# A change to a kernel

A Trainium2 kernel in Tile for eight cores. Each change is traced through the code before it is run; then its result is given, and at the end why.

## The inputs

From the reference program:

~~~python
D_MODEL = 1024
BATCH = 1
SEQ = 1024
DEPTH = 1
CHUNK = 64
D_MIX = D_MODEL
D_ATTN = D_MIX // 2
D_SSM = D_MIX - D_ATTN
HEAD_DIM = 64
N_Q_HEADS = D_ATTN // HEAD_DIM
N_KV_HEADS = 2
GQA_GROUP = N_Q_HEADS // N_KV_HEADS
D_KV = N_KV_HEADS * HEAD_DIM
WINDOW = 128
WINDOW_CHUNKS = WINDOW // CHUNK
SSM_GROUP_CH = 16
N_SSM_GROUPS = D_SSM // SSM_GROUP_CH
SSM_STATE = 64
D_IN_PROJ = D_ATTN + 2 * D_KV + D_SSM
D_FF = 2816
EPS = 1e-6
DT_MIN = 1e-3
DT_MAX = 1e-1
kernel_name = "hymba_swa_sink_s5_macaron"
~~~

The reference program's inputs, by name, type and shape, before any split over the cores:

~~~text
x: bfloat16 [1, 1024, 1024]
ff1_norm: bfloat16 [1, 1024]
ff1_w_gate: bfloat16 [1, 1024, 2816]
ff1_w_up: bfloat16 [1, 1024, 2816]
ff1_w_down: bfloat16 [1, 2816, 1024]
mix_norm: bfloat16 [1, 1024]
w_in: bfloat16 [1, 1024, 1280]
sink: bfloat16 [1, 8]
a_re: bfloat16 [1, 32, 64]
a_im: bfloat16 [1, 32, 64]
b_re: bfloat16 [1, 32, 64, 16]
b_im: bfloat16 [1, 32, 64, 16]
c_re: bfloat16 [1, 32, 16, 64]
c_im: bfloat16 [1, 32, 16, 64]
d_skip: bfloat16 [1, 512]
log_dt: bfloat16 [1, 32]
w_glu: bfloat16 [1, 512, 512]
b_glu: bfloat16 [1, 512]
attn_out_norm: bfloat16 [1, 512]
ssm_out_norm: bfloat16 [1, 512]
w_out: bfloat16 [1, 1024, 1024]
ff2_norm: bfloat16 [1, 1024]
ff2_w_gate: bfloat16 [1, 1024, 2816]
ff2_w_up: bfloat16 [1, 1024, 2816]
ff2_w_down: bfloat16 [1, 2816, 1024]
final_norm: bfloat16 [1024]
~~~

## The kernel

This version passes the check below. Parts that the changes do not touch are left out, as marked.

~~~python
import math
import numpy as np
import concourse.bass as bass
import concourse.tile as tile
from concourse import mybir
from concourse.kernels.custom_comms.operand import DstId, remote_transfer
from concourse.libnrt import (
    PhysicalAddress,
    TRN2_NUM_CORES_PER_NODE,
    get_dma_mask_from_physical,
    logical_to_physical_core_id,
)
F32 = mybir.dt.float32
BF16 = mybir.dt.bfloat16
ALU = mybir.AluOpType
ACT = mybir.ActivationFunctionType
AX = mybir.AxisListType
GROUPS = [list(range(8))]
EPS = 1e-6
D = 1024
KT = 8
NM = 11
DEPTH = 4
MAGIC = 12582912.0
TWO_PI = 6.2831845
NODE = TRN2_NUM_CORES_PER_NODE
SLOT_ALIKE = all(
# ... lines 28 to 67 left out
def input_shard_spec():
    g8 = ("core_a", "core_b", "hbm")
    return {
        "ff1_w_gate": (None, None, "hbm"),
        "ff1_w_up": (None, None, "hbm"),
        "ff1_w_down": (None, "hbm", None),
        "ff2_w_gate": (None, None, "hbm"),
        "ff2_w_up": (None, None, "hbm"),
# ... lines 76 to 85 left out
def kernel(tc, ins, outs):
# ... lines 87 to 89 left out
    from contextlib import ExitStack
    bf = ml_dtypes.bfloat16
    V, gp, sp, act = nc.vector, nc.gpsimd, nc.sync, nc.scalar
    ident_np = np.eye(128, dtype=np.float32)
    pe_ = np.arange(128)
    kc = np.arange(128)
    dist = np.abs((pe_ % 64)[:, None] - (kc[None, :] - 64)).astype(np.float32)
    slope = lambda c: 2.0 ** -(2 * c + pe_ // 64 + 1.0)
    bias_np = np.stack([-slope(c)[:, None] * dist for c in range(4)], 1).reshape(128, 512)
    pair_np = (pe_[:, None] % 64 == pe_[None, :] % 64).astype(np.float32)
    tau_np = np.tile(np.concatenate([np.arange(9), np.arange(7, -1, -1), np.arange(128)])[None].astype(np.float32), (128, 1))
    cst_np = np.concatenate([ident_np, bias_np, tau_np, pair_np], 1).astype(bf)
    flag_np = np.zeros((8, 1), np.float32)
    flag_np[0, 0] = -1e30
    c_cst = nc.inline_tensor(cst_np, name="c_cst")
    c_flag = nc.inline_tensor(flag_np, name="c_flag")
    with ExitStack() as es:
        wp = es.enter_context(tc.tile_pool(name="wp", bufs=1))
        cp = es.enter_context(tc.tile_pool(name="cp", bufs=1))
        wk = es.enter_context(tc.tile_pool(name="wk", bufs=1))
        sg_pool = es.enter_context(tc.tile_pool(name="sgp", bufs=2))
        PS = bass.MemoryType.PSUM
        pg_ = es.enter_context(tc.tile_pool(name="pg", bufs=2, space=PS))
        pd_ = es.enter_context(tc.tile_pool(name="pd", bufs=2, space=PS))
        pm_ = es.enter_context(tc.tile_pool(name="pm", bufs=4, space=PS))
        def mbank(shape, dt=F32, name="mb"):
            return pm_.tile(shape, dt, tag="m", name=name)
        def dbank():
            return pd_.tile([128, 512], F32, tag="d", name="db")
        def pt2(name, shape, dt=F32):
            return wk.tile(shape, dt, name=name)
        HF = [slice(0, 64), slice(64, 128)]
        OWN, PRT = HF
        mhalf = cp.tile([128, 1], F32, name="mhalf")
        V.memset(mhalf[:], -0.5)
        mone = cp.tile([128, 2], F32, name="mone")
        V.memset(mone[:], -1.0)
        wact = cp.tile([128, 1], F32, name="wact")
        junk = cp.tile([128, 512], BF16, name="junk")
        V.memset(junk[:], 0.0)
        def warm(n):
            ps = pg_.tile([128, 512], F32, tag="g", name="pw")
            for _ in range(n):
                nc.tensor.matmul(ps[:], junk[:, 0:128], junk[:], start=True, stop=True)
        def gain_bc(nm, src, ld, tag=None):
            t = cp.tile([128, D], BF16, name=nm, tag=tag or nm)
            ld(out=t[:], in_=src.partition_broadcast(128))
            return t
        def gain_half(nm, src, ld):
            t = cp.tile([128, 512], BF16, name=nm)
            for j in range(2):
                ld(out=t[HF[j], :], in_=src[j * 512:(j + 1) * 512].partition_broadcast(64))
            return t
        g1 = gain_bc("g1", ins["ff1_norm"][0], act.dma_start)
        cst = cp.tile([128, 913], BF16, name="cst")
        act.dma_start(out=cst[:], in_=c_cst[:])
        ident = cst[:, 0:128]
        TAU = cst[:, 640:785]
        pid_s = sp.partition_id()
        xin = [cp.tile([128, D], BF16, name="xin%d" % h) for h in range(2)]
        own_t = pid_s * 64
        prt_t = (pid_s // 2) * 128 + ((pid_s + 1) % 2) * 64
        def load_x(h):
            xh = ins["x"][0, 512 * h:512 * (h + 1), :]
            sp.dma_start(out=xin[h][OWN, :], in_=xh[bass.ds(own_t, 64), :])
            sp.dma_start(out=xin[h][PRT, :], in_=xh[bass.ds(prt_t, 64), :])
        xres = [cp.tile([128, 512], BF16, name="xres%d" % h) for h in range(2)]
        def load_xres(h):
            xh = ins["x"][0, 512 * h:512 * (h + 1), :]
            for j in range(2):
                sp.dma_start(out=xres[h][HF[j], :], in_=xh[bass.ds(own_t, 64), j * 512:(j + 1) * 512])
        stg = cp.tile([128, 83], BF16, name="stg")
        cl = cp.tile([32, 2, 128], BF16, name="cl")
        bglr = cp.tile([1, 512], BF16, name="bglr")
        flag = cp.tile([128, 1], F32, name="flag")
        def small_loads():
            gp.dma_start(out=stg[:, 2:4], in_=ins["a_im"][0].rearrange("(q g) p -> (g p) q", g=2))
            for g in range(2):
                gp.dma_start(out=stg[g * 64:(g + 1) * 64, 4:6], in_=ins["log_dt"][0].rearrange("(q g) -> g q", g=2)[g].partition_broadcast(64))
            gp.dma_start(out=stg[:, 0:2], in_=ins["a_re"][0].rearrange("(q g) p -> (g p) q", g=2))
            for k, nm in enumerate(("b_re", "b_im")):
                gp.dma_start(out=stg[:, 6 + 32 * k:38 + 32 * k].rearrange("p (q h) -> p q h", q=2), in_=ins[nm][0].rearrange("(q g) p h -> (g p) q h", g=2))
            yield
            for k, nm in enumerate(("c_re", "c_im")):
                for q in range(2):
                    gp.dma_start(out=cl[q * 16:(q + 1) * 16, k, :].rearrange("h (g p) -> h g p", g=2), in_=ins[nm][0, 2 * q:2 * q + 2].rearrange("g h p -> h g p"))
            for h in range(2):
                gp.dma_start(out=stg[h * 64:(h + 1) * 64, 70:71], in_=ins["d_skip"][0].rearrange("(c o) -> c o", o=1))
            gp.dma_start(out=stg[:, 71:75], in_=ins["attn_out_norm"][0].rearrange("(k p) -> p k", p=128))
            gp.dma_start(out=stg[:, 75:79], in_=ins["ssm_out_norm"][0].rearrange("(k p) -> p k", p=128))
            for e in range(2):
                gp.dma_start(out=stg[e * 64:(e + 1) * 64, 79:83], in_=ins["sink"][0].rearrange("(c e) -> e c", e=2)[e].partition_broadcast(64))
            gp.dma_start(out=bglr[:], in_=ins["b_glu"][:])
            pid_g = gp.partition_id()
            gp.dma_start(out=flag[:], in_=c_flag[bass.ds(pid_g, 1), :].partition_broadcast(128).rearrange("p a b -> p (a b)"))
            yield
        flight = []
        def paced(out, in_):
            i = sp.dma_start(out=out, in_=in_)
            if len(flight) >= DEPTH:
                tc.add_manual_dep(
                    i.ins, flight[-DEPTH].ins.name,
                    mybir.DependencyInfo(mybir.DependencyClass.Sync, mybir.DependencyReason.DATA),
                    reason="loads in flight")
            flight.append(i)
        def load_gu(wgd, wud):
            gs, us = [], []
            for i in range(6):
                w = 256 if i < 5 else 128
                g = wp.tile([128, KT, w], BF16, tag="ag%d" % i, name="wg%d" % i)
                u = wp.tile([128, KT, w], BF16, tag="au%d" % i, name="wu%d" % i)
                n = 2 if i < 5 else 1
                for t, d in ((g, wgd), (u, wud)):
                    v = d[0, :, i * 256:i * 256 + w].rearrange("(k p) f -> p k f", p=128)
                    for j in range(n):
                        ks = slice(j * KT // n, (j + 1) * KT // n)
                        paced(t[:, ks, :], v[:, ks, :])
                gs.append(g)
                us.append(u)
            return gs, us
        def load_d(wdd):
            ds_ = [wp.tile([128, 2 if i < 5 else 1, D], BF16, tag="ad%d" % i, name="wd%d" % i) for i in range(6)]
            for j in range(2):
                sl = slice(j * 512, (j + 1) * 512)
                for i in range(6):
                    n = 2 if i < 5 else 1
                    paced(ds_[i][:, :, sl], wdd[0, 2 * i * 128:(2 * i + n) * 128, sl].rearrange("(n p) d -> p n d", p=128))
            return ds_
        sl_ = small_loads()
        next(sl_)
        load_x(0)
        load_x(1)
        f1g, f1u = load_gu(ins["ff1_w_gate"], ins["ff1_w_up"])
        for h in range(2):
            load_xres(h)
        f1d = load_d(ins["ff1_w_down"])
        gmix = gain_half("gmix", ins["mix_norm"][0], paced)
        w_in = wp.tile([128, KT, 1280], BF16, name="w_in")
        w_out = wp.tile([128, KT, D], BF16, name="w_out")
        w_glu = wp.tile([128, 4, 512], BF16, name="w_glu")
        def load_k(t, src, lo, hi, step):
            v = src[0, :, lo:hi].rearrange("(k p) f -> p k f", p=128)
            for k in range(0, t.shape[1], step):
                paced(t[:, k:k + step, lo:hi], v[:, k:k + step, :])
        load_k(w_in, ins["w_in"], 768, 1280, 2)
        load_k(w_in, ins["w_in"], 512, 768, 4)
        load_k(w_in, ins["w_in"], 0, 512, 2)
        load_k(w_glu, ins["w_glu"], 0, 512, 2)
        load_k(w_out, ins["w_out"], 0, D, 1)
        def load_f2():
            g2 = gain_half("g2", ins["ff2_norm"][0], paced)
            f2g, f2u = load_gu(ins["ff2_w_gate"], ins["ff2_w_up"])
            f2d = load_d(ins["ff2_w_down"])
            gf = gain_half("gf", ins["final_norm"][:], paced)
            return g2, f2g, f2u, f2d, gf
        ones = cp.tile([128, 1], BF16, name="ones")
        V.memset(ones[:], 1.0 / 512)
        onesr = cp.tile([1, 64], BF16, name="onesr")
        V.memset(onesr[:], 1.0)
        def rstd_of(ss, rows, eps, name):
            e = wk.tile([128, 1], F32, name=name + "_e")
            r = wk.tile([128, 1], F32, name=name + "_r")
            if len(ss) == 2:
                V.scalar_tensor_tensor(e[rows], ss[0], eps, ss[1], ALU.add, ALU.add)
            else:
                V.tensor_scalar(e[rows], ss[0], eps, None, ALU.add)
            gp.tensor_tensor(r[rows], e[rows], mhalf[rows], ALU.pow)
            return r
        def norm_x():
            ss, xs, r = [], [], []
            for h in range(2):
                ss.append(wk.tile([128, 2], F32, name="x%d_ss" % h))
                xs.append(wk.tile([128, D], BF16, tag="xs%d" % h, name="x%d_xs" % h))
                V.scalar_tensor_tensor(xs[h][:, 0:512], xin[h][:, 0:512], 1.0 / D, xin[h][:, 0:512], ALU.mult, ALU.mult, accum_out=ss[h][:, 0:1])
                act.activation(xs[h][:, 512:1024], xin[h][:, 512:1024], ACT.Square, scale=1.0 / 32, accum_out=ss[h][:, 1:2])
                r.append(rstd_of([ss[h][:, 0:1], ss[h][:, 1:2]], slice(0, 128), EPS, "x%d" % h))
            for h in range(2):
                for i in range(2):
                    sl = slice(i * 512, (i + 1) * 512)
                    V.scalar_tensor_tensor(xs[h][:, sl], xin[h][:, sl], r[h][:], g1[:, sl], ALU.mult, ALU.mult)
            return xs
        pairs = cp.tile([128, 128], F32, name="pairs")
        def norm_sq(xt, h, name):
            ss = wk.tile([128, 1], F32, name=name + "_ss")
            ys = wk.tile([128, 512], BF16, tag="ys%d" % h, name=name + "_ys")
            act.activation(ys[:], xt[:], ACT.Square, scale=1.0 / 32, accum_out=ss[:])
            return ss, ys
        def norm_r(n, name):
            pss = mbank([128, 1])
            nc.tensor.matmul(pss[:], pairs[:], n[0][:], start=True, stop=True)
            return rstd_of([pss[:]], slice(0, 128), EPS, name)
        def norm_y(n, xt, r, gh):
            V.scalar_tensor_tensor(n[1][:], xt[:], r[:], gh[:], ALU.mult, ALU.mult)
            return n[1]
        def norm_own(xt, gh, h, name):
            n = norm_sq(xt, h, name)
            return norm_y(n, xt, norm_r(n, name), gh)
        def transpose_own(ys, dst):
            pt = mbank([128, 4, 128], BF16)
            for a in range(4):
                nc.tensor.transpose(pt[:, a, :], ys[:, a * 128:(a + 1) * 128], ident)
            pv = pt[:].rearrange("p a (b t) -> p a b t", b=2)
            act.copy(dst[:, 0:2], pv[:, 0:2])
            V.tensor_copy(dst[:, 2:4], pv[:, 2:4])
        def transpose_x(xs, dst, both):
            for i in range(2):
                pt = mbank([128, 4, 128], BF16)
                for k in range(4):
                    kt = i * 4 + k
                    nc.tensor.transpose(pt[:, k, :], xs[:, kt * 128:(kt + 1) * 128], ident)
                if i == 1 and both:
                    V.tensor_copy(dst[:, 4:8, :], pt[:])
                else:
                    act.copy(dst[:, 4 * i:4 * i + 4, :], pt[:])
        def gu(gs, us, xv, hT, i, bank=None):
            n = 2 if i < 5 else 1
            ps = mbank([128, 2, 2, 128]) if bank else pg_.tile([128, 2, 2, 128], F32, tag="g", name="ps")
            for b in range(n):
                for j, w in enumerate((gs, us)):
                    for kt in range(KT):
                        nc.tensor.matmul(ps[:, j, b, :], w[i][:, kt, b * 128:(b + 1) * 128], xv(kt), start=(kt == 0), stop=(kt == KT - 1))
            th = sg_pool.tile([128, 2, 128], F32, tag="th", name="th")
            act.activation(th[:, 0:n, :], ps[:, 0, 0:n, :], ACT.Tanh, scale=0.5)
            tm = sg_pool.tile([128, 2, 128], F32, tag="tm", name="tm")
            f2 = lambda ap: ap.rearrange("p b t -> p (b t)")
            V.scalar_tensor_tensor(f2(tm[:, 0:n, :]), f2(th[:, 0:n, :]), 1.0, f2(ps[:, 0, 0:n, :]), ALU.add, ALU.mult)
            V.tensor_tensor(hT[:, 2 * i:2 * i + n, :], tm[:, 0:n, :], ps[:, 1, 0:n, :], ALU.mult)
        X = [wk.tile([128, 512], F32, name="X%d" % h) for h in range(2)]
        T = [wk.tile([128, 512], F32, name="T%d" % h) for h in range(2)]
        def down_steps(ds_, hT, resid, h, snd):
            for j in range(2):
                sl = slice(j * 512, (j + 1) * 512)
                ps = dbank()
                for m in range(NM):
                    nc.tensor.matmul(ps[:], hT[:, m, :], ds_[m // 2][:, m % 2, sl], start=(m == 0), stop=(m == NM - 1))
                    if m == NM - 1:
                        act.copy(snd[PRT, sl], ps[PRT, :])
                    yield
                V.scalar_tensor_tensor(T[h][HF[j], :], ps[OWN, :], 0.25, resid[HF[j], :], ALU.mult, ALU.add)
                yield
        def take(gen, n):
            for _ in range(n):
                next(gen, None)
        def new_snd(h, name):
            return wk.tile([128, D], BF16, tag="xs%d" % h, name=name + "snd")
        def down(ds_, hT, resid, h, snd):
            for _ in down_steps(ds_, hT, resid, h, snd):
                pass
        def swap(snd, h):
            rcv = RCV[h]
            exch(tc, CX[0], [rcv[:]], lambda r: [(r ^ 1, snd[PRT, j * 512:(j + 1) * 512], rcv[HF[j], :], 8) for j in range(2)], 16)
        def join(h):
            V.scalar_tensor_tensor(X[h][:], RCV[h][:], 0.25, T[h][:], ALU.mult, ALU.add)
        def new_h2():
            return wk.tile([128, NM, 2, 128], BF16, tag="hT", name="hT2")
        khal = [wk.tile([128, 2, 64], BF16, name="khal%d" % h) for h in range(3)]
        vhal = [wk.tile([64, 128], BF16, name="vhal%d" % h) for h in range(3)]
        V.memset(khal[0][:], 0.0)
        V.memset(vhal[0][:], 0.0)
        RCV = [wk.tile([128, 512], BF16, name="rcv%d" % h) for h in range(2)]
        xTx = wk.tile([128, 2 * D], BF16, name="xTx")
        XTB = [xTx[:, h * D:(h + 1) * D] for h in range(2)]
        CX = [None]
        def settle():
            c, _, sends = CX[0]
            for k, n, srcs in sends:
                c.wait_inc(c.sems[k], n, acquire_for_writing=srcs, block_collective=True)
        P = {}
        stf = wk.tile([128, 83], F32, name="stf")
        are, aim, ldt = stf[:, 0:2], stf[:, 2:4], stf[:, 4:6]
        def prep_a():
# ... lines 361 to 366 left out
            def frac(en, dst, src, shape, name):
                r = pt2(name + "_r", shape)
                en.tensor_scalar(r[:], src, MAGIC, MAGIC, ALU.add, ALU.subtract)
                en.tensor_tensor(dst, src, r[:], ALU.subtract)
# ... lines 371 to 380 left out
            NA = 17
            ang = wk.tile([128, 2, 2, 145], F32, tag="pr_", name="ang")
# ... lines 383 to 403 left out
            CO = tri[:, 1, :, NA:145]
            SI = tri[:, 0, :, NA:145]
# ... lines 406 to 409 left out
        VB = pt2("VB", [128, 2, 2, 4, 2, 64], BF16)
        CL = pt2("CL", [128, 2, 2, 9, 64], BF16)
        Kw = pt2("Kw", [128, 7, 2, 64], BF16)
        rsc = pt2("rsc", [128, 2, 2, 64])
        def prep_b():
# ... lines 415 to 439 left out
            def cmul(en, a_r, a_i, b_r, b_i, shape, name):
                ts = [wk.tile(shape, F32, tag="cm%s%d" % ("v" if en is V else "p", i), name=name + "t%d" % i) for i in range(4)]
# ... lines 442 to 458 left out
            def make_CL(en, q):
# ... lines 460 to 466 left out
                for g in range(2):
                    rs = slice(g * 64, (g + 1) * 64)
                    cs = slice((2 * q + g) * 16, (2 * q + g + 1) * 16)
                    for p_, ia, ib in ((0, 0, 1), (1, 2, 3)):
                        en.tensor_tensor(CL[rs, q, p_, 0, cs], ts[ia][rs, 0, :], ts[ib][rs, 0, :], ALU.subtract)
                        cv = CL[rs, q, p_, 1:9, cs].rearrange("p (ii ih) h -> p ih ii h", ih=2)
                        ca = ts[ia][rs, 1:9, :].rearrange("p (ih ii) h -> p ih ii h", ih=2)
                        cb = ts[ib][rs, 1:9, :].rearrange("p (ih ii) h -> p ih ii h", ih=2)
                        en.tensor_tensor(cv, ca, cb, ALU.subtract)
                    yield
# ... lines 477 to 479 left out
            for q in range(2):
# ... lines 481 to 483 left out
                bib = Bi[:, q, :].unsqueeze(1).broadcast_to([128, 8, 16])
                ts = cmul(V, lrb, lib, brb, bib, [128, 8, 16], "vb%d" % q)
                yield
                for g in range(2):
                    rs = slice(g * 64, (g + 1) * 64)
                    cs = slice((2 * q + g) * 16, (2 * q + g + 1) * 16)
                    tv = [t[rs].rearrange("p (jh jj) h -> p jj jh h", jh=2) for t in ts]
                    V.tensor_tensor(VB[rs, q, 0, :, :, cs], tv[0], tv[1], ALU.subtract)
                    V.tensor_tensor(VB[rs, q, 1, :, :, cs], tv[2], tv[3], ALU.add)
                yield
            BD = pt2("BD", [128, 2, 2, 2, 64], BF16)
            for k in range(2):
                V.tensor_copy(BD[:, :, :, k, :], VB[:, :, :, 3, 1, :])
            for _ in make_CL(V, 1):
                yield
            gp.tensor_copy(stf[:, 70:83], stg[:, 70:83])
            biast = [pt2("biast0", [128, 4, 128], BF16), cst[:, 128:640].rearrange("p (c k) -> p c k", c=4)]
            gp.tensor_scalar(biast[0][:, :, 0:64], biast[1][:, :, 0:64], flag[:], None, ALU.add)
            gp.tensor_copy(biast[0][:, :, 64:128], biast[1][:, :, 64:128])
            Vw = pt2("Vw", [128, 2, 2, 4, 128], BF16)
            P.update(Vw=Vw, Kw=Kw, CL=CL, bias=biast)
            yield "K"
            pk = mbank([128, 8, 64])
            n = 0
            for q in range(2):
                for pr in range(2):
                    nc.tensor.matmul(pk[:].rearrange("p t h -> p (t h)"), BD[:, q, pr].rearrange("p j c -> p (j c)"),
                                     CL[:, q, pr, 0:8, :].rearrange("p t h -> p (t h)"), start=(n == 0), stop=(n == 3))
                    n += 1
# ... lines 513 to 517 left out
            V.tensor_copy(Kw[64:128, 4:7, 1, :], pk[64:128, 1:7:2, :])
            V.scalar_tensor_tensor(Kw[0:64, 3, 0, :], ident[0:64, 0:64], dsk[0:64], pk[0:64, 0, :], ALU.mult, ALU.add)
            V.scalar_tensor_tensor(Kw[64:128, 3, 1, :], ident[64:128, 64:128], dsk[64:128], pk[64:128, 0, :], ALU.mult, ALU.add)
            yield
            pvs = []
            for q in range(2):
                pv = mbank([128, 2, 4, 128], BF16)
                for pr in range(2):
                    for jj in range(4):
                        nc.tensor.transpose(pv[:, pr, jj, :], VB[:, q, pr, jj].rearrange("p a c -> p (a c)"), ident)
                pvs.append(pv)
            yield
            act.copy(Vw[:, 0], pvs[0][:])
            yield
            act.copy(Vw[:, 1], pvs[1][:])
        Ss, Zs = [], []
        for h in range(2):
            Ss.append(wk.tile([128, 2, 2, 65], BF16, name="S%d" % h))
            Zs.append(wk.tile([128, 2, 2, 64], F32, name="Z%d" % h))
        V.memset(Ss[0][:, :, :, 0:1], 0.0)
        def t_(name, h, shape, dt=BF16, rows=None):
            one = name in ("rA", "rB", "rR", "pr_", "pn", "pTs", "aT", "asq", "sT", "sF", "ssq", "thg")
            return wk.tile(shape, dt, name="%s%d" % (name, h), tag=name if one else "%s%d" % (name, h))
        M = [{"urcv": wk.tile([128, 8, 32], BF16, name="urcv%d" % h), "zb": wk.tile([128, 4, 64], BF16, name="zb%d" % h)} for h in range(2)]
        def m_n1(h):
            M[h]["n"] = norm_sq(X[h], h, "nm%d" % h)
        def m_n2(h):
            M[h]["r"] = norm_r(M[h]["n"], "nm%d" % h)
        def m_n3(h):
            M[h]["ys"] = norm_y(M[h]["n"], X[h], M[h]["r"], gmix)
        def m_t(h):
            W = M[h]
            xTm4 = t_("xTm", h, [128, 4, 2, 64])
            transpose_own(W["ys"], xTm4)
            W["xTm"] = lambda kt: xTm4[:, kt % 4, kt // 4, :]
        def m_u(h):
            W = M[h]
            xTm = W["xTm"]
            pu = mbank([128, 4, 64])
            for c in range(4):
                for kt in range(KT):
                    nc.tensor.matmul(pu[:, c, :], w_in[:, kt, 768 + c * 128:768 + (c + 1) * 128], xTm(kt), start=(kt == 0), stop=(kt == KT - 1))
            ub = t_("ub", h, [128, 4, 2, 32])
            for jh in range(2):
                i_ap = pu[:].rearrange("p c (k jh jj) -> p c k jh jj", jh=2, jj=4)[:, :, :, jh, :]
                o_ap = ub[:, :, jh, :].rearrange("p c (k jj) -> p c k jj", jj=4)
                if jh == 0:
                    act.copy(o_ap, i_ap)
                else:
                    V.tensor_copy(o_ap, i_ap)
            W["ub"] = ub
        def s_u(h):
            ub = M[h]["ub"]
            urcv = M[h]["urcv"]
            exch(
                tc, CX[0], [urcv[:]],
                lambda r: [
                    (d, ub[d % 2 * 64:d % 2 * 64 + 64, d // 2, jh, :], urcv[jh * 64:jh * 64 + 64, r, :], 1)
                    for d in range(8) for jh in range(2)
                ], 16)
        def m_kv(h):
            W = M[h]
            xTm = W["xTm"]
            pkv = mbank([128, 2, 128])
            for kt in range(KT):
                nc.tensor.matmul(pkv[:, 0, 0:64], w_in[:, kt, 512:640], xTm(kt), start=(kt == 0), stop=(kt == KT - 1))
            for kt in range(KT):
                nc.tensor.matmul(pkv[64:128, 1, :], xTm(kt), w_in[:, kt, 640:768], start=(kt == 0), stop=(kt == KT - 1))
            kown = t_("kown", h, [128, 2, 64])
            vt = t_("vt", h, [128, 128])
            act.copy(kown[:, 0, :], pkv[:, 0, 0:64])
            V.tensor_copy(kown[0:64, 1, :], pkv[64:128, 0, 0:64])
            V.tensor_copy(kown[64:128, 1, :], pkv[0:64, 0, 0:64])
            act.copy(vt[64:128, :], pkv[64:128, 1, :])
            W.update(kown=kown, vt=vt)
        def s_kv(h):
            kown, vt = M[h]["kown"], M[h]["vt"]
            def halo(r):
                to = h if r < 7 else h + 1
                d = (r + 1) % 8
                return [(d, kown[:], khal[to][:], 4), (d, vt[64:128, :], vhal[to][:], 4)]
            if h == 0:
                exch(tc, CX[0], [khal[0][:], vhal[0][:], khal[1][:], vhal[1][:]], halo, 8)
            else:
                exch(tc, CX[0], [khal[1][:], vhal[1][:], khal[2][:], vhal[2][:]], halo, 8)
        def m_q(h):
            W = M[h]
            xTm = W["xTm"]
            pq = mbank([128, 4, 64])
            for c in range(4):
                for kt in range(KT):
                    nc.tensor.matmul(pq[:, c, :], w_in[:, kt, c * 128:(c + 1) * 128], xTm(kt), start=(kt == 0), stop=(kt == KT - 1))
            qT = t_("qT", h, [128, 4, 64])
            act.mul(qT[:], pq[:], 0.125)
            W["qT"] = qT
        def m_ssm(h):
            W = M[h]
            urcv = W["urcv"]
            U = urcv[:].rearrange("p r (k jj) -> p (r k) jj", jj=4)
            Vw, Kw, CL = P["Vw"], P["Kw"], P["CL"]
            tb = [128, 2, 2, 64]
            COb = P["CO"][:, :, h * 64:(h + 1) * 64].unsqueeze(1).broadcast_to(tb)
            SIb = P["SI"][:, :, h * 64:(h + 1) * 64].unsqueeze(1).broadcast_to(tb)
            pv = mbank(tb)
            W["U"] = U
            for pr in range(2):
                for q in range(2):
                    for jj in range(4):
                        nc.tensor.matmul(pv[:, pr, q, :], Vw[:, q, pr, jj, :], U[:, :, jj], start=(jj == 0), stop=(jj == 3))
            A, B, R = t_("rA", h, tb, F32), t_("rB", h, tb, F32), t_("rR", h, tb, F32)
            V.tensor_tensor(A[:], pv[:], COb, ALU.mult)
            V.tensor_tensor(B[:], pv[:], SIb, ALU.mult)
            V.tensor_tensor(R[:, 0], A[:, 0], B[:, 1], ALU.add)
            V.tensor_tensor(R[:, 1], A[:, 1], B[:, 0], ALU.subtract)
            W.update(A=A, B=B, R=R, COb=COb, SIb=SIb)
        def m_scan(h):
            W = M[h]
            A, B, R, COb, SIb = (W[k] for k in ("A", "B", "R", "COb", "SIb"))
            S, Z = Ss[h], Zs[h]
            if h == 1:
                car = wk.tile([128, 2, 2], F32, name="car")
                V.tensor_tensor(car[:], Zs[0][:, :, :, 63], P["r8"].unsqueeze(1).broadcast_to([128, 2, 2]), ALU.mult)
                V.tensor_tensor(R[:, :, :, 0], R[:, :, :, 0], car[:], ALU.add)
                V.tensor_copy(S[:, :, :, 0:1], Ss[0][:, :, :, 64:65])
            fl = lambda ap: ap.rearrange("p a q k -> p (a q k)")
            V.tensor_tensor_scan(fl(Z[:]), fl(P["rsc"][:]), fl(R[:]), 0.0, ALU.mult, ALU.add)
            V.tensor_tensor(A[:], Z[:], COb, ALU.mult)
            V.tensor_tensor(B[:], Z[:], SIb, ALU.mult)
            V.tensor_tensor(S[:, 0, :, 1:65], A[:, 0], B[:, 1], ALU.subtract)
            V.tensor_tensor(S[:, 1, :, 1:65], B[:, 0], A[:, 1], ALU.add)
        def m_conv(h):
            U, Kw = M[h]["U"], P["Kw"]
            py = mbank([128, 64, 4])
            M[h]["py"] = py
            for dd in (0, 1, 2, 3, -1, -2, -3):
                j0, j1 = max(0, -dd), min(4, 4 - dd)
                nc.tensor.matmul(py[:, :, j0 + dd:j1 + dd], Kw[:, dd + 3].rearrange("p a h -> p (a h)"), U[:, :, j0:j1], start=(dd == 0), stop=False)
        def m_y(h):
            W, CL, S = M[h], P["CL"], Ss[h]
            py = W["py"]
            n = 0
            for q in range(2):
                for pr in range(2):
                    for ii in range(4):
                        n += 1
                        lh = CL[:, q, pr, 1 + 2 * ii:3 + 2 * ii, :].rearrange("p a h -> p (a h)")
                        nc.tensor.matmul(py[:, :, ii], lh, S[:, pr, q, 0:64], start=False, stop=(n == 16))
            zs = t_("zs", h, [64, 64, 2, 4])
            for ih in range(2):
                act.activation(zs[:, :, ih, :], py[ih * 64:(ih + 1) * 64], ACT.Gelu_apprx_tanh)
            W["zs"] = zs
        def s_z(h):
            zf = M[h]["zs"][:].rearrange("p k a b -> p (k a b)")
            zb = M[h]["zb"]
            exch(
                tc, CX[0], [zb[:]],
                lambda r: [
                    (d, zf[:, d * 64:(d + 1) * 64], zb[r % 2 * 64:r % 2 * 64 + 64, r // 2, :], 2) for d in range(8)
                ], 16)
        def m_attn(h):
            W = M[h]
            kown, vt, qT = W["kown"], W["vt"], W["qT"]
            V.tensor_copy(vt[0:64, :], vhal[h][:])
            sc = mbank([128, 4, 128])
            nc.tensor.matmul(sc[:], ident, P["bias"][h][:, :, :], start=True, stop=False)
            for src, off in ((kown, 64), (khal[h], 0)):
                for c in range(4):
                    for e in range(2):
                        rw = slice(e * 64, (e + 1) * 64)
                        nc.tensor.matmul(sc[rw, c, off:off + 64], qT[rw, c, :], src[rw, 0 if e == c // 2 else 1, :], start=False, stop=(off == 0 and c == 3))
            nmx = t_("nmx", h, [128, 4], F32)
            V.tensor_reduce(nmx[:], sc[:], AX.X, ALU.max)
            mx = t_("mx", h, [128, 4], F32)
            V.tensor_tensor(mx[:], nmx[:], P["sink"], ALU.max)
            ngm = t_("ngm", h, [128, 4], F32)
            V.tensor_scalar(ngm[:], mx[:], -1.0, None, ALU.mult)
            esk = t_("esk", h, [128, 4], F32)
            V.tensor_tensor(esk[:], P["sink"], mx[:], ALU.subtract)
            pr_ = t_("pr_", h, [128, 4, 128], F32)
            dsum = t_("dsum", h, [128, 4], F32)
            act.activation(esk[:], esk[:], ACT.Exp)
            for c in range(4):
                act.activation(pr_[:, c, :], sc[:, c, :], ACT.Exp, bias=ngm[:, c:c + 1], accum_out=dsum[:, c:c + 1])
            W.update(pr_=pr_, dsum=dsum, esk=esk)
        def m_attn_b(h):
            W = M[h]
            pr_, dsum, esk, vt = W["pr_"], W["dsum"], W["esk"], W["vt"]
            V.tensor_tensor(dsum[:], dsum[:], esk[:], ALU.add)
            V.reciprocal(dsum[:], dsum[:])
            pn = t_("pn", h, [128, 4, 128])
            V.tensor_tensor(pn[:], pr_[:], dsum[:].unsqueeze(2).broadcast_to([128, 4, 128]), ALU.mult)
            pT = mbank([128, 4, 128], BF16)
            for c in range(4):
                nc.tensor.transpose(pT[:, c, :], pn[:, c, :], ident)
            pTs = t_("pTs", h, [128, 4, 128])
            act.copy(pTs[:], pT[:])
            W["pTs"] = pTs
        def m_attn_c(h):
            W = M[h]
            pTs, vt = W["pTs"], W["vt"]
            po = mbank([128, 4, 64])
            for kv in range(2):
                for e in range(2):
                    nc.tensor.matmul(po[e * 64:(e + 1) * 64, 2 * kv:2 * kv + 2, :], vt[:, kv * 64:(kv + 1) * 64], pTs[:, 2 * kv:2 * kv + 2, e * 64:(e + 1) * 64], start=True, stop=True)
            asq = t_("asq", h, [128, 4, 64])
            act.activation(asq[:], po[:], ACT.Square)
            aT = t_("aT", h, [128, 4, 64])
            V.tensor_tensor(aT[:], po[:], P["ga"].unsqueeze(2).broadcast_to([128, 4, 64]), ALU.mult)
            W.update(aT=aT, asq=asq)
        if True:
# ... lines 728 to 733 left out
            def branch_mm(src, w0):
# ... lines 735 to 738 left out
                return ps
            def branch_add(ps, r, base, dst):
                V.scalar_tensor_tensor(dst[:], ps[:], r[:], base[:], ALU.mult, ALU.add)
        def m_ao_r(h):
            M[h]["ra"] = branch_r(M[h]["asq"], EPS, "ra%d" % h)
        def m_ao_mm(h):
            M[h]["pa"] = branch_mm(M[h]["aT"], 0)
        def m_ao_add(h):
            branch_add(M[h]["pa"], M[h]["ra"], X[h], T[h])
        def m_glu(h):
            W = M[h]
            zb = W["zb"]
            pgl = mbank([128, 4, 64])
            for nt in range(4):
                nc.tensor.matmul(pgl[:, nt, :], bglr[:, nt * 128:(nt + 1) * 128], onesr[:], start=True, stop=False)
                for m in range(4):
                    nc.tensor.matmul(pgl[:, nt, :], w_glu[:, m, nt * 128:(nt + 1) * 128], zb[:, m, :], start=False, stop=(m == 3))
            W["pgl"] = pgl
        def m_glu_t(h):
            W = M[h]
            pgl, zb = W["pgl"], W["zb"]
            th = t_("thg", h, [128, 4, 64], F32)
            act.activation(th[:], pgl[:], ACT.Tanh, scale=0.5)
            sF = t_("sF", h, [128, 4, 64], F32)
            fl3 = lambda ap: ap.rearrange("p a b -> p (a b)")
            V.scalar_tensor_tensor(fl3(sF[:]), fl3(th[:]), 1.0, fl3(zb[:]), ALU.add, ALU.mult)
            ssq = t_("ssq", h, [128, 4, 64])
            act.activation(ssq[:], sF[:], ACT.Square)
            sT = t_("sT", h, [128, 4, 64])
            V.tensor_tensor(sT[:], sF[:], P["gs"].unsqueeze(2).broadcast_to([128, 4, 64]), ALU.mult)
            W.update(sT=sT, ssq=ssq)
        def m_go_r(h):
            M[h]["rs"] = branch_r(M[h]["ssq"], 4 * EPS, "rs%d" % h)
        def m_go(h):
            branch_add(branch_mm(M[h]["sT"], 4), M[h]["rs"], T[h], X[h])
        def m_x2a(h):
            M[h]["n"] = norm_sq(X[h], h, "n2%d" % h)
        def m_x2b(h):
            M[h]["r"] = norm_r(M[h]["n"], "n2%d" % h)
        def m_x2c(h):
            M[h]["y2"] = norm_y(M[h]["n"], X[h], M[h]["r"], g2)
        def m_x2(h):
            xT2 = XTB[h].rearrange("p (s a b t) -> p s a b t", s=2, a=4, b=2)
            transpose_own(M[h]["y2"], xT2[:, 0])
            M[h]["xT2"] = xT2
        def s_x2(h):
            xT2 = M[h]["xT2"]
            exch(tc, CX[0], [xT2[:, 1]], lambda r: [(r ^ 1, xT2[:, 0], xT2[:, 1], 16)], 16)
        allo = [None]
        def final(h):
            M[h]["yo"] = norm_own(X[h], gf, h, "nf%d" % h)
        def s_final(h):
            al, yo = allo[0], M[h]["yo"]
            exch(tc, CX[0], [al[:, h]], lambda r: [(0, yo[:], al[:, h, r, :], 8)],
                 lambda r: 64 if r == 0 else 0)
        def store(h):
            with tc.If(pid_s == 0):
                for j in range(2):
                    ov = out[0, 512 * h:512 * (h + 1), j * 512:(j + 1) * 512].rearrange("(r t) d -> t r d", t=64)
                    sp.dma_start(out=ov, in_=allo[0][HF[j], h])
        ET = mybir.EngineType
        pb = prep_b()
        ca = ExitStack()
        recv_a = [t[:] for t in khal + vhal] + XTB + [RCV[h][:] for h in range(2)] + [M[h][n][:] for h in range(2) for n in ("urcv", "zb")]
# ... lines 803 to 806 left out
        pa = prep_a()
        act.activation(wact[:], mhalf[:], ACT.Exp)
        warm(22)
        xs = norm_x()
        xTv = xTx[:].rearrange("p (k h t) -> p k h t", k=KT, h=2)
        transpose_x(xs[0], xTv[:, :, 0, :], False)
        warm(2)
        transpose_x(xs[1], xTv[:, :, 1, :], True)
        next(pa)
        hT = new_h2()
        v0, v1 = [lambda kt, h=h: xTv[:, kt, h, :] for h in range(2)]
        hA, hB = hT[:, :, 0, :], hT[:, :, 1, :]
        def gA(i):
            gu(f1g, f1u, v0, hA, i, True)
        def gB(i):
            gu(f1g, f1u, v1, hB, i, True)
        gA(0)
        next(pa)
        next(pa)
        next(sl_)
        gp.tensor_copy(pairs[:], cst[:, 785:913])
        gB(0)
        for _ in pa:
            pass
        gA(1)
        gB(1)
        next(pb)
        gA(2)
        gA(3)
        next(pb)
        gB(2)
        next(pb)
        gA(4)
        next(pb)
        gA(5)
        next(pb)
        gB(3)
        next(pb)
        gB(5)
        sA = new_snd(0, "f10")
        dA = down_steps(f1d, hA, xres[0], 0, sA)
        next(pb)
        take(dA, 12)
        next(pb)
        take(dA, 12)
        assert next(pb) == "K"
        g2, f2g, f2u, f2d, gf = load_f2()
        xa, xb = [XTB[h].rearrange("p (s a b t) -> p s a b t", s=2, a=4, b=2) for h in range(2)]
        va = lambda kt: xa[:, :, kt % 4, kt // 4, :]
        vb = lambda kt: xb[:, :, kt % 4, kt // 4, :]
        swap(sA, 0)
        sB = new_snd(1, "f11")
        dn = down_steps(f1d, hB, xres[1], 1, sB)
        gB(4)
        next(pb)
        take(dn, 6)
        join(0)
        m_n1(0)
        next(pb)
        m_n2(0)
        next(pb)
        next(pb)
        m_n3(0)
        next(pb)
        take(dn, 3)
        m_t(0)
        next(pb, None)
        take(dn, 1)
        m_u(0)
        s_u(0)
        m_kv(0)
        s_kv(0)
        m_q(0)
        take(dn, 13)
        swap(sB, 1)
        m_ssm(0)
        m_conv(0)
        m_attn(0)
        m_scan(0)
        take(dn, 1)
        warm(4)
        m_y(0)
        s_z(0)
        warm(3)
        m_attn_b(0)
        warm(2)
        join(1)
        m_n1(1)
        m_attn_c(0)
        warm(1)
        m_n2(1)
        m_ao_r(0)
        m_ao_mm(0)
        m_n3(1)
        m_ao_add(0)
        m_t(1)
        m_glu(0)
        m_glu_t(0)
        m_u(1)
        m_go_r(0)
        m_go(0)
        s_u(1)
        m_x2a(0)
        m_kv(1)
        s_kv(1)
        m_q(1)
        m_x2b(0)
        m_ssm(1)
        m_x2c(0)
        warm(3)
        m_x2(0)
        s_x2(0)
        h2 = wk.tile([128, 2, NM, 128], BF16, tag="hT", name="h2")
        h2a, h2b = h2[:, 0], h2[:, 1]
        m_conv(1)
        m_scan(1)
        warm(3)
        m_y(1)
        s_z(1)
        m_attn(1)
        gu(f2g, f2u, va, h2a, 0)
        m_attn_b(1)
        m_attn_c(1)
        m_ao_r(1)
        m_glu(1)
        m_glu_t(1)
        m_ao_mm(1)
        m_ao_add(1)
        gu(f2g, f2u, va, h2a, 1)
        m_go_r(1)
        m_go(1)
        m_x2a(1)
        gu(f2g, f2u, va, h2a, 2)
        m_x2b(1)
        m_x2c(1)
        gu(f2g, f2u, va, h2a, 3)
        m_x2(1)
        s_x2(1)
        settle()
        ca.close()
        allo[0] = wp.tile([128, 2, 8, 512], BF16, tag="w_in", name="allo")
        recv_b = [allo[0][:]] + [RCV[h][:] for h in range(2)]
        CX[0] = [es.enter_context(tc.collective(replica_groups=GROUPS, shared_outs=recv_b, sems=8, stream="b")), 0, []]
        gu(f2g, f2u, va, h2a, 4)
        gu(f2g, f2u, va, h2a, 5)
        s2a = new_snd(0, "f20")
        down(f2d, h2a, X[0], 0, s2a)
        swap(s2a, 0)
        for i in range(3):
            gu(f2g, f2u, vb, h2b, i)
        join(0)
        final(0)
        s_final(0)
        s2b = new_snd(1, "f21")
        for i in range(3, 6):
            gu(f2g, f2u, vb, h2b, i)
        down(f2d, h2b, X[1], 1, s2b)
        store(0)
        swap(s2b, 1)
        join(1)
        final(1)
        s_final(1)
        store(1)
        settle()
~~~

## The check

Each version is built for the chip and then run in the instruction-level simulator with its race detector on. The run must end, and the outputs must be finite and agree with the reference within bounds. A version can fail by a data race, a semaphore race, a deadlock, NaN or inf, wrong values, a read of memory that it has not written, or a refusal by the build. The simulator fills memory that was never written with NaN and refuses most reads of bytes that still belong to an earlier tile. Tile gives a tile its slot at its first write; tiles of one tag take their slots in the order in which the code first writes them, while other ready work may be reordered; a deadlock over slots is found when the kernel is built.

## Change 1, to the kernel above

~~~diff
--- before.py
+++ after.py
@@ -98,9 +98,10 @@
     bias_np = np.stack([-slope(c)[:, None] * dist for c in range(4)], 1).reshape(128, 512)
     pair_np = (pe_[:, None] % 64 == pe_[None, :] % 64).astype(np.float32)
     tau_np = np.tile(np.concatenate([np.arange(9), np.arange(7, -1, -1), np.arange(128)])[None].astype(np.float32), (128, 1))
-    cst_np = np.concatenate([ident_np, bias_np, tau_np, pair_np], 1).astype(bf)
+    cst_np = np.concatenate([ident_np, tau_np, pair_np], 1).astype(bf)
     flag_np = np.zeros((8, 1), np.float32)
     flag_np[0, 0] = -1e30
+    c_bias = nc.inline_tensor(bias_np.astype(bf), name="c_bias")
     c_cst = nc.inline_tensor(cst_np, name="c_cst")
     c_flag = nc.inline_tensor(flag_np, name="c_flag")
     with ExitStack() as es:
@@ -122,6 +123,8 @@
         OWN, PRT = HF
         mhalf = cp.tile([128, 1], F32, name="mhalf")
         V.memset(mhalf[:], -0.5)
+        epst = cp.tile([128, 1], F32, name="epst")
+        V.memset(epst[:], EPS)
         mone = cp.tile([128, 2], F32, name="mone")
         V.memset(mone[:], -1.0)
         wact = cp.tile([128, 1], F32, name="wact")
@@ -141,10 +144,11 @@
                 ld(out=t[HF[j], :], in_=src[j * 512:(j + 1) * 512].partition_broadcast(64))
             return t
         g1 = gain_bc("g1", ins["ff1_norm"][0], act.dma_start)
-        cst = cp.tile([128, 913], BF16, name="cst")
+        cst = cp.tile([128, 401], BF16, name="cst")
+        cbias = cp.tile([128, 512], BF16, name="cbias")
         act.dma_start(out=cst[:], in_=c_cst[:])
         ident = cst[:, 0:128]
-        TAU = cst[:, 640:785]
+        TAU = cst[:, 128:273]
         pid_s = sp.partition_id()
         xin = [cp.tile([128, D], BF16, name="xin%d" % h) for h in range(2)]
         own_t = pid_s * 64
@@ -194,18 +198,16 @@
             flight.append(i)
         def load_gu(wgd, wud):
             gs, us = [], []
-            for i in range(6):
-                w = 256 if i < 5 else 128
-                g = wp.tile([128, KT, w], BF16, tag="ag%d" % i, name="wg%d" % i)
-                u = wp.tile([128, KT, w], BF16, tag="au%d" % i, name="wu%d" % i)
-                n = 2 if i < 5 else 1
-                for t, d in ((g, wgd), (u, wud)):
+            for i in range(5):
+                w, cuts = (256, (0, 4, 8)) if i < 4 else (384, (0, 3, 6, 8))
+                for nm, d, ts in (("g", wgd, gs), ("u", wud, us)):
+                    t = wp.tile([128, KT, w], BF16, tag="a%s%d" % (nm, i), name="w%s%d" % (nm, i))
                     v = d[0, :, i * 256:i * 256 + w].rearrange("(k p) f -> p k f", p=128)
-                    for j in range(n):
-                        ks = slice(j * KT // n, (j + 1) * KT // n)
-                        paced(t[:, ks, :], v[:, ks, :])
-                gs.append(g)
-                us.append(u)
+                    for a, b in zip(cuts, cuts[1:]):
+                        paced(t[:, a:b, :], v[:, a:b, :])
+                    ts.append(lambda kt, b, t=t: t[:, kt, b * 128:(b + 1) * 128])
+            for ts in (gs, us):
+                ts.append(lambda kt, b, f=ts[4]: f(kt, b + 2))
             return gs, us
         def load_d(wdd):
             ds_ = [wp.tile([128, 2 if i < 5 else 1, D], BF16, tag="ad%d" % i, name="wd%d" % i) for i in range(6)]
@@ -220,9 +222,10 @@
         load_x(0)
         load_x(1)
         f1g, f1u = load_gu(ins["ff1_w_gate"], ins["ff1_w_up"])
+        f1d = load_d(ins["ff1_w_down"])
         for h in range(2):
             load_xres(h)
-        f1d = load_d(ins["ff1_w_down"])
+        sp.dma_start(out=cbias[:], in_=c_bias[:])
         gmix = gain_half("gmix", ins["mix_norm"][0], paced)
         w_in = wp.tile([128, KT, 1280], BF16, name="w_in")
         w_out = wp.tile([128, KT, D], BF16, name="w_out")
@@ -278,6 +281,14 @@
             pss = mbank([128, 1])
             nc.tensor.matmul(pss[:], pairs[:], n[0][:], start=True, stop=True)
             return rstd_of([pss[:]], slice(0, 128), EPS, name)
+        def norm_r_sqrt(n, name):
+            pss = mbank([128, 1])
+            nc.tensor.matmul(pss[:], pairs[:], n[0][:], start=True, stop=True)
+            e = wk.tile([128, 1], F32, name=name + "_e")
+            r = wk.tile([128, 1], F32, name=name + "_r")
+            act.activation(e[:], pss[:], ACT.Sqrt, bias=epst[:])
+            V.reciprocal(r[:], e[:])
+            return r
         def norm_y(n, xt, r, gh):
             V.scalar_tensor_tensor(n[1][:], xt[:], r[:], gh[:], ALU.mult, ALU.mult)
             return n[1]
@@ -307,13 +318,15 @@
             for b in range(n):
                 for j, w in enumerate((gs, us)):
                     for kt in range(KT):
-                        nc.tensor.matmul(ps[:, j, b, :], w[i][:, kt, b * 128:(b + 1) * 128], xv(kt), start=(kt == 0), stop=(kt == KT - 1))
-            th = sg_pool.tile([128, 2, 128], F32, tag="th", name="th")
-            act.activation(th[:, 0:n, :], ps[:, 0, 0:n, :], ACT.Tanh, scale=0.5)
-            tm = sg_pool.tile([128, 2, 128], F32, tag="tm", name="tm")
-            f2 = lambda ap: ap.rearrange("p b t -> p (b t)")
-            V.scalar_tensor_tensor(f2(tm[:, 0:n, :]), f2(th[:, 0:n, :]), 1.0, f2(ps[:, 0, 0:n, :]), ALU.add, ALU.mult)
-            V.tensor_tensor(hT[:, 2 * i:2 * i + n, :], tm[:, 0:n, :], ps[:, 1, 0:n, :], ALU.mult)
+                        nc.tensor.matmul(ps[:, j, b, :], w[i](kt, b), xv(kt), start=(kt == 0), stop=(kt == KT - 1))
+            def rest():
+                th = sg_pool.tile([128, 2, 128], F32, tag="th", name="th")
+                act.activation(th[:, 0:n, :], ps[:, 0, 0:n, :], ACT.Tanh, scale=0.5)
+                tm = sg_pool.tile([128, 2, 128], F32, tag="tm", name="tm")
+                f2 = lambda ap: ap.rearrange("p b t -> p (b t)")
+                V.scalar_tensor_tensor(f2(tm[:, 0:n, :]), f2(th[:, 0:n, :]), 1.0, f2(ps[:, 0, 0:n, :]), ALU.add, ALU.mult)
+                V.tensor_tensor(hT[:, 2 * i:2 * i + n, :], tm[:, 0:n, :], ps[:, 1, 0:n, :], ALU.mult)
+            return rest
         X = [wk.tile([128, 512], F32, name="X%d" % h) for h in range(2)]
         T = [wk.tile([128, 512], F32, name="T%d" % h) for h in range(2)]
         def down_steps(ds_, hT, resid, h, snd):
@@ -323,7 +336,11 @@
                 for m in range(NM):
                     nc.tensor.matmul(ps[:], hT[:, m, :], ds_[m // 2][:, m % 2, sl], start=(m == 0), stop=(m == NM - 1))
                     if m == NM - 1:
-                        act.copy(snd[PRT, sl], ps[PRT, :])
+                        a = slice(j * 512, j * 512 + 256)
+                        b = slice(j * 512 + 256, (j + 1) * 512)
+                        act.copy(snd[PRT, a if j else sl], ps[PRT, 0:256 if j else 512])
+                        if j:
+                            V.tensor_copy(snd[PRT, b], ps[PRT, 256:512])
                     yield
                 V.scalar_tensor_tensor(T[h][HF[j], :], ps[OWN, :], 0.25, resid[HF[j], :], ALU.mult, ALU.add)
                 yield
@@ -497,12 +514,12 @@
             for _ in make_CL(V, 1):
                 yield
             gp.tensor_copy(stf[:, 70:83], stg[:, 70:83])
-            biast = [pt2("biast0", [128, 4, 128], BF16), cst[:, 128:640].rearrange("p (c k) -> p c k", c=4)]
-            gp.tensor_scalar(biast[0][:, :, 0:64], biast[1][:, :, 0:64], flag[:], None, ALU.add)
-            gp.tensor_copy(biast[0][:, :, 64:128], biast[1][:, :, 64:128])
+            biast = [pt2("biast0", [128, 4, 128], BF16), cbias[:].rearrange("p (c k) -> p c k", c=4)]
             Vw = pt2("Vw", [128, 2, 2, 4, 128], BF16)
             P.update(Vw=Vw, Kw=Kw, CL=CL, bias=biast)
             yield "K"
+            gp.tensor_scalar(biast[0][:, :, 0:64], biast[1][:, :, 0:64], flag[:], None, ALU.add)
+            gp.tensor_copy(biast[0][:, :, 64:128], biast[1][:, :, 64:128])
             pk = mbank([128, 8, 64])
             n = 0
             for q in range(2):
@@ -785,8 +802,12 @@
             xT2 = M[h]["xT2"]
             exch(tc, CX[0], [xT2[:, 1]], lambda r: [(r ^ 1, xT2[:, 0], xT2[:, 1], 16)], 16)
         allo = [None]
-        def final(h):
-            M[h]["yo"] = norm_own(X[h], gf, h, "nf%d" % h)
+        def fin_a(h):
+            M[h]["n"] = norm_sq(X[h], h, "nf%d" % h)
+        def fin_b(h, sqrt=False):
+            M[h]["r"] = (norm_r_sqrt if sqrt else norm_r)(M[h]["n"], "nf%d" % h)
+        def fin_c(h):
+            M[h]["yo"] = norm_y(M[h]["n"], X[h], M[h]["r"], gf)
         def s_final(h):
             al, yo = allo[0], M[h]["yo"]
             exch(tc, CX[0], [al[:, h]], lambda r: [(0, yo[:], al[:, h, r, :], 8)],
@@ -817,32 +838,31 @@
         v0, v1 = [lambda kt, h=h: xTv[:, kt, h, :] for h in range(2)]
         hA, hB = hT[:, :, 0, :], hT[:, :, 1, :]
         def gA(i):
-            gu(f1g, f1u, v0, hA, i, True)
+            gu(f1g, f1u, v0, hA, i, True)()
         def gB(i):
-            gu(f1g, f1u, v1, hB, i, True)
+            return gu(f1g, f1u, v1, hB, i, True)
         gA(0)
         next(pa)
         next(pa)
         next(sl_)
-        gp.tensor_copy(pairs[:], cst[:, 785:913])
-        gB(0)
+        gp.tensor_copy(pairs[:], cst[:, 273:401])
+        gB(0)()
         for _ in pa:
             pass
         gA(1)
-        gB(1)
+        gB(1)()
         next(pb)
         gA(2)
         gA(3)
         next(pb)
-        gB(2)
+        gB(2)()
         next(pb)
         gA(4)
         next(pb)
         gA(5)
         next(pb)
-        gB(3)
-        next(pb)
-        gB(5)
+        gB(5)()
+        next(pb)
         sA = new_snd(0, "f10")
         dA = down_steps(f1d, hA, xres[0], 0, sA)
         next(pb)
@@ -857,89 +877,89 @@
         swap(sA, 0)
         sB = new_snd(1, "f11")
         dn = down_steps(f1d, hB, xres[1], 1, sB)
-        gB(4)
-        next(pb)
-        take(dn, 6)
+        gB(3)()
+        next(pb)
         join(0)
         m_n1(0)
         next(pb)
+        next(pb)
         m_n2(0)
         next(pb)
-        next(pb)
+        r4 = gB(4)
         m_n3(0)
-        next(pb)
-        take(dn, 3)
+        next(pb, None)
         m_t(0)
-        next(pb, None)
-        take(dn, 1)
+        r4()
+        take(dn, 2)
         m_u(0)
         s_u(0)
         m_kv(0)
         s_kv(0)
         m_q(0)
-        take(dn, 13)
-        swap(sB, 1)
+        take(dn, 6)
         m_ssm(0)
         m_conv(0)
         m_attn(0)
         m_scan(0)
-        take(dn, 1)
-        warm(4)
+        take(dn, 9)
         m_y(0)
         s_z(0)
-        warm(3)
         m_attn_b(0)
-        warm(2)
+        take(dn, 7)
+        swap(sB, 1)
+        m_attn_c(0)
+        m_ao_r(0)
+        m_ao_mm(0)
+        m_ao_add(0)
+        m_glu(0)
+        m_glu_t(0)
+        m_go_r(0)
         join(1)
         m_n1(1)
-        m_attn_c(0)
-        warm(1)
+        m_go(0)
         m_n2(1)
-        m_ao_r(0)
-        m_ao_mm(0)
+        m_x2a(0)
         m_n3(1)
-        m_ao_add(0)
+        m_x2b(0)
         m_t(1)
-        m_glu(0)
-        m_glu_t(0)
+        m_x2c(0)
         m_u(1)
-        m_go_r(0)
-        m_go(0)
         s_u(1)
-        m_x2a(0)
-        m_kv(1)
-        s_kv(1)
-        m_q(1)
-        m_x2b(0)
-        m_ssm(1)
-        m_x2c(0)
-        warm(3)
         m_x2(0)
         s_x2(0)
         h2 = wk.tile([128, 2, NM, 128], BF16, tag="hT", name="h2")
         h2a, h2b = h2[:, 0], h2[:, 1]
+        def fA(i):
+            gu(f2g, f2u, va, h2a, i)()
+        def fB(i):
+            gu(f2g, f2u, vb, h2b, i)()
+        m_kv(1)
+        s_kv(1)
+        m_q(1)
+        m_ssm(1)
+        m_scan(1)
         m_conv(1)
-        m_scan(1)
-        warm(3)
+        fA(0)
         m_y(1)
         s_z(1)
         m_attn(1)
-        gu(f2g, f2u, va, h2a, 0)
+        fA(1)
         m_attn_b(1)
+        fA(2)
         m_attn_c(1)
         m_ao_r(1)
         m_glu(1)
         m_glu_t(1)
         m_ao_mm(1)
         m_ao_add(1)
-        gu(f2g, f2u, va, h2a, 1)
+        fA(3)
         m_go_r(1)
         m_go(1)
         m_x2a(1)
-        gu(f2g, f2u, va, h2a, 2)
+        fA(4)
         m_x2b(1)
         m_x2c(1)
-        gu(f2g, f2u, va, h2a, 3)
+        fA(5)
         m_x2(1)
         s_x2(1)
         settle()
@@ -947,24 +967,29 @@
         allo[0] = wp.tile([128, 2, 8, 512], BF16, tag="w_in", name="allo")
         recv_b = [allo[0][:]] + [RCV[h][:] for h in range(2)]
         CX[0] = [es.enter_context(tc.collective(replica_groups=GROUPS, shared_outs=recv_b, sems=8, stream="b")), 0, []]
-        gu(f2g, f2u, va, h2a, 4)
-        gu(f2g, f2u, va, h2a, 5)
         s2a = new_snd(0, "f20")
         down(f2d, h2a, X[0], 0, s2a)
         swap(s2a, 0)
-        for i in range(3):
-            gu(f2g, f2u, vb, h2b, i)
+        fB(0)
+        fB(1)
         join(0)
-        final(0)
+        fin_a(0)
+        fB(2)
+        fin_b(0)
+        fB(3)
+        fin_c(0)
         s_final(0)
         s2b = new_snd(1, "f21")
-        for i in range(3, 6):
-            gu(f2g, f2u, vb, h2b, i)
+        fB(4)
+        fB(5)
+        act.activation(wact[:], epst[:], ACT.Sqrt)
         down(f2d, h2b, X[1], 1, s2b)
         store(0)
         swap(s2b, 1)
         join(1)
-        final(1)
+        fin_a(1)
+        fin_b(1, True)
+        fin_c(1)
         s_final(1)
         store(1)
         settle()
~~~

### Trace

1. The diff, in order.
- Constants: `cst` shrinks from 913 to 401 columns. The bias moves to a new DRAM constant `c_bias` and tile `cbias` [128,512]. `TAU` becomes 128:273. `epst` [128,1] is new.
- `load_gu`: five tiles per matrix, tags `ag0..4` and `au0..4`. The fifth is 384 wide, cut at (0,3,6,8). The entries become lambdas.
- Loads: `f1d` is loaded before `xres`; `cbias` is loaded on SP.
- `norm_r_sqrt` is new, using ScalarE Sqrt and VectorE reciprocal.
- `gu` returns `rest`, the tanh and multiply part.
- `down_steps`: for j=1 the send copy is split between ScalarE and VectorE.
- `prep_b`: the two `biast[0]` writes move behind `yield "K"`.
- `final` is split into `fin_a`, `fin_b` and `fin_c`.
- The schedule is reordered: `gB` returns a closure, and the `next(pb)` and `take(dn, ..)` calls are redistributed.

2. Constants. The columns are 128 + 145 + 128 = 401: ident 0:128, tau 128:273, pairs 273:401. `pairs` is copied from `cst[:, 273:401]`. `cbias` is filled by `sp.dma_start(out=cbias[:], in_=c_bias[:])`, earlier in the program than the GpSimd read in `prep_b`. Each name has its writer.

3. `load_gu`. For i=0, `w=256`, and the cuts give rows 0:4 and 4:8. For i=4, columns 1024:1408 are loaded in rows 0:3, 3:6 and 6:8, so all eight are covered. The lambdas bind `t=t` and `f=ts[4]`. Entry 5 with b=0 reads b+2=2, columns 256:384 of the fifth tile, which are weight columns 1280:1408. The width is 11 × 128 = 1408, as `NM = 11` requires. The storage per matrix is unchanged (4 × 256 + 384 = 1408 columns).

4. Does the new order leave an `hT` block unwritten? The `rest` closures called for half B are `gB(0)()`, `gB(1)()`, `gB(2)()`, `gB(5)()`, `gB(3)()` and `r4()`. They cover blocks 0..10, and `r4()` precedes `take(dn, 2)`. `gA`, `fA` and `fB` all end in `()`. No block is missed.

5. Is `dn` exhausted before `swap(sB, 1)`? One j has 11 yields in the matmul loop and one after the add, so 24 in all. The takes are 2 + 6 + 9 + 7 = 24. The 11th next runs matmul m=10 and the copy of j=0; the 24th runs the add of j=1. `sB` and `T[1]` are complete before `swap` and `join(1)`.

6. Slots: the f2 loads in `ag3`, `ag4` and `ad*` come in the code before `gB(3)`, `gB(4)` and `dn` finish with the f1 tiles. The release depends on all accessors, so those DMAs wait on SP. Already in the passing code `load_f2()` precedes `gB(4)` and all of `dn`; now `dn` also lies behind `m_ssm(0)` and `m_y(0)`, which need `s_u(0)` and `s_kv(0)`. The queue used by `exch` is in a left-out body, so this possible cycle cannot be closed from the printed lines. It also cannot be asserted.

7. The generator `pb`, up to "K". Before: nexts after `gB(1)`, `gA(3)`, `gB(2)`, `gA(4)`, `gA(5)` and `gB(3)`, one after `dA` is made, one after the first `take(dA, 12)`, then the assert: the ninth next yields "K". After: after `gB(1)()`, `gA(3)`, `gB(2)()`, `gA(4)`, `gA(5)` and `gB(5)()`, then the same three. "K" is again the ninth, so the assert holds.

8. The generator after "K", passing code. The calls are `next(pb)` after `gB(4)` (1), after `m_n1(0)` (2), two after `m_n2(0)` (3, 4), after `m_n3(0)` (5), and `next(pb, None)` after `m_t(0)` (6). Calls 1 to 5 have no default, so each must meet a yield or raise StopIteration. Thus at least five yields lie behind "K". Three are printed: after the last `Kw` write, after the `pvs` transposes, and between the `Vw` copies. The others must be in the left-out part of `prep_b`, and the count is forced by the passing calls, not guessed. The sixth call runs what follows the fifth yield.

9. The generator after "K", changed code. The calls are after `gB(3)()` (1), two after `m_n1(0)` (2, 3), after `m_n2(0)` (4), and `next(pb, None)` after `m_n3(0)` (5). No later line touches `pb`. The diff adds no yield and removes none from `prep_b`; it only moves two GpSimd instructions behind "K". So five resumptions now stand where there were six.

10. Which instructions are lost? The fifth resumption stops at the fifth yield. With five yields, that is the one between `act.copy(Vw[:, 0], pvs[0][:])` and `act.copy(Vw[:, 1], pvs[1][:])`. With more yields it would stop earlier still. In every case the final statement, the copy to `Vw[:, 1]`, is not issued. Could the default in `next(pb, None)` run it? The default only replaces StopIteration; it does not drain the generator.

11. Who reads `Vw[:, 1]`? `m_ssm(0)` runs `nc.tensor.matmul(pv[:, pr, q, :], Vw[:, q, pr, jj, :], U[:, :, jj], ...)` for q in 0, 1. For q=1, pr=0, jj=0 the stationary operand is `Vw[:, 1, 0, 0, :]`. `Vw` comes from `pt2`, pool `wk`, with its own tag and one buffer; the only printed writers of `Vw` are the two copies at the end of `prep_b`. The 2 × 4 × 128 bf16 elements per partition of q=1 (2048 bytes) therefore have no writer before TensorE reads them. `Vw[:, 0]` is written, so the tile does have a slot and a missing first write need not stop the build. The read takes NaN fill, and the NaN would pass through `pv`, `A`, `R` and the scan into `S` and `py`.

12. Remaining places.
- `biast[0]` is written at resumption 1 after "K", before `m_attn(0)`.
- The split copy in `down_steps` has ScalarE and VectorE reading one PSUM bank. The Trainium skill's PSUM page makes that a collision if simultaneous, read against read included; Tile orders same-bank accesses of two engines within a tensor.
- The 16-bit outputs of these copies go to SBUF, so the PSUM narrow-write rule does not apply.
- `norm_r_sqrt`: the bias `epst` is a written [128,1] tile, and `pss` is legal for ScalarE. The ScalarE page advises VectorE's reciprocal, which is used here, and calls Sqrt's budget loose but measures at most 58 ULP over [1,2).
- `fin_a`, `fin_b` and `fin_c` keep `M[h]["n"]` and `["r"]` in order, and no other use of those keys for that h comes between.

13. Weighing. The slot and queue question of step 6 is only possible and rests on unseen lines. Steps 8 to 11 hold on every schedule: one resumption of `pb` too few, `Vw[:, 1]` unwritten, and `m_ssm(0)` reading it. NaN in the outputs would be the consequence; the first event is the read of memory that was never written. The version is expected to fail there.

Verdict before the run: it reads memory that it has not written, or goes out of bounds (chance of passing: 4 in 100).

### Result

The version read memory that it had not written, or went out of bounds.

~~~text
concourse.bass_interp.WorkerFailure: Worker process crashed during simulation: 1 (exit code 1), 2 (exit code 1), 3 (exit code 1), 4 (exit code 1), 5 (exit code 1), 6 (exit code 1), 8 (exit code 1)
Worker 1 raised RuntimeError: Attempt to read data for sbuf tensor Vw_882 (id: 150) accessed memory that's uninitialized
(The other workers' errors are in this exception's `raised`, and on stderr.)
~~~

## Trying a fix

Steps 8 to 11 found this fault: the uninitialized `Vw_882` that Worker 1 reports is the `Vw` whose `q=1` half stays uncopied, because `pb` stops short of its end. A repair must run `pb` out before `m_ssm(0)`; its last call, `next(pb, None)`, is the place.

~~~diff
--- before.py
+++ after.py
@@ -888,5 +888,6 @@
         r4 = gB(4)
         m_n3(0)
-        next(pb, None)
+        for _ in pb:
+            pass
         m_t(0)
         r4()
~~~

The loop ends only at StopIteration, so the copy to `Vw[:, 1]` is issued ahead of `m_ssm(0)`, however many yields remain. At that point both `pvs` banks and the bank of `gB(4)` may be live; `m_t(0)` takes the fourth of tag `m`, which fits. The failing run got past the build, so the slot cycle of step 6 did not arise there. The reordered exchanges, whose bodies are left out, remain the main risk of a hidden second fault. Chance of passing: 80 in 100.

The patched version passed the check.

The pass confirms that running `pb` out is enough, and no second fault showed; the patched version was not run on a chip. The patch cures the fault and keeps the whole change. It gives up one step of spreading: the last copy is now issued ahead of `m_t(0)`, not after it as in the first kernel. An extra `next(pb, None)` after `m_t(0)` would likewise precede `m_ssm(0)`. The bank count was not tested alone.

## Why change 1 failed

The deciding rule comes from the code: statements behind a `yield` are emitted only if the generator is resumed once more. In the first kernel the `next(pb, None)` after `m_t(0)` was the sixth resumption behind "K" and issued the last copy. A chip would be harmed too by the change: no instruction that the printed code issues writes those bytes, and TensorE would multiply whatever they held (not run).

The trace in hindsight. The trace's forecast was right, by the right cause. Steps 8 to 10 decided it by counting six resumptions against five, and step 11 found the reader. The nine calls to "K", the 24 steps of `dn` and the 2048 bytes of `Vw[:, 1]` recount correctly.

Step 6 is loose where it says "now `dn` also lies behind `m_ssm(0)`": the first 2 + 6 = 8 of the 24 steps still precede it. In the first kernel the takes 6 + 3 + 1 + 13 make 23, and the 24th step already followed `m_ssm(0)`. That step is an add that reads no weight tile, so for the readers of the f1 tiles the point of step 6 stands. Step 6 is also wrong that `m_ssm(0)` and `m_y(0)` need `s_kv(0)`: they use what `s_u(0)` brings into `urcv`, while `khal` and `vhal`, which `s_kv(0)` fills, are read by `m_attn(0)`. Step 9 says that the diff "only moves two GpSimd instructions" in `prep_b`; it also takes `biast[1]` from `cbias` in place of `cst`, which does not alter the count.

Step 6 left a possible queue cycle open because `exch` is left out; the patched version has the same order there and passed, so the check found no deadlock. Steps 8 and 10 inferred yields in a left-out part. The first kernel's pass fixes them at five behind "K": its first five calls need at least that many, and its sixth had to emit the last copy. The NaN spreading to outputs was not seen, since the run stopped at the read.

To carry over. When a reordering moves or drops `next()` calls on an instruction-emitting generator, count resumptions against yields up to the first reader of each of its outputs; `next(gen, None)` neither drains the generator nor reports leftover statements.
